# A change to a kernel

A Trainium2 kernel in Tile. Each change is traced through the code before it is run; then its result is given, and at the end why.

## The inputs

From the reference program:

~~~python
D_MODEL = 2048
BATCH = 1
SEQ = 512
DEPTH = 1
MIX_WIDTH = D_MODEL
ATTN_WIDTH = MIX_WIDTH // 2
REC_WIDTH = MIX_WIDTH - ATTN_WIDTH
N_ATTN_HEADS = 8
V_HEAD_DIM = ATTN_WIDTH // N_ATTN_HEADS
QK_NOPE_DIM = 128
QK_ROPE_DIM = 64
QK_HEAD_DIM = QK_NOPE_DIM + QK_ROPE_DIM
Q_LORA_RANK = 512
KV_LORA_RANK = 256
ROPE_THETA = 10000.0
Q_BLOCK = 128
N_REC_HEADS = 8
REC_HEAD_DIM = REC_WIDTH // N_REC_HEADS
CONV_WIDTH = 4
LRU_C = 8.0
N_PEER_HEADS = 8
PEER_TOPK = 16
N_KEYS = 128
N_EXPERTS = N_KEYS * N_KEYS
PEER_QUERY_DIM = 256
PEER_HALF = PEER_QUERY_DIM // 2
TOKEN_CHUNK = 128
EPS = 1e-6
OFF_CQ = 0
OFF_CKV = OFF_CQ + Q_LORA_RANK
OFF_KR = OFF_CKV + KV_LORA_RANK
OFF_XR = OFF_KR + QK_ROPE_DIM
OFF_YG = OFF_XR + REC_WIDTH
IN_COLS = OFF_YG + REC_WIDTH
kernel_name = "hymba_mla_rglru_peer_layer"
~~~

The reference program's inputs, by name, type and shape:

~~~text
x: float32 [1, 512, 2048]
positions: int32 [1, 512]
mix_norm_g: float32 [1, 2048]
w_in: float32 [1, 2048, 2880]
q_norm_g: float32 [1, 512]
w_uq: float32 [1, 512, 1536]
kv_norm_g: float32 [1, 256]
w_ukv: float32 [1, 256, 2048]
q_head_norm_g: float32 [1, 192]
k_head_norm_g: float32 [1, 192]
conv_w: float32 [1, 4, 1024]
conv_b: float32 [1, 1024]
w_rgate: float32 [1, 8, 128, 128]
b_rgate: float32 [1, 1024]
w_igate: float32 [1, 8, 128, 128]
b_igate: float32 [1, 1024]
lru_lambda: float32 [1, 1024]
attn_out_norm_g: float32 [1, 1024]
rec_out_norm_g: float32 [1, 1024]
w_out: float32 [1, 2048, 2048]
ffn_norm_g: float32 [1, 2048]
peer_w_q: float32 [1, 2048, 2048]
peer_keys_1: float32 [1, 8, 128, 128]
peer_keys_2: float32 [1, 8, 128, 128]
peer_u: float32 [1, 16384, 2048]
peer_v: float32 [1, 16384, 2048]
~~~

## The kernel

This version passes the check below. Parts that the changes do not touch are left out, as marked.

~~~python
import math
import numpy as np
import concourse.bass as bass
import concourse.tile as tile
from concourse import mybir
F32 = mybir.dt.float32
F32R = mybir.dt.float32r
BF = mybir.dt.bfloat16
I32 = mybir.dt.int32
U32 = mybir.dt.uint32
AF = mybir.ActivationFunctionType
OP = mybir.AluOpType
AX = mybir.AxisListType
PSUM = bass.MemoryType.PSUM
DRAM = bass.MemoryType.DRAM
S, D = 512, 2048
KT = D // 128
EPS = 1e-6
NTT = S // 128
# ... lines 20 to 25 stand in the diff
K_ID, K_PERM, K_SEL, K_SELR, K_SELK, K_IOTA, K_INVF, K_SGN, K_I16 = 0, 128, 256, 271, 286, 294, 422, 423, 424
NCST = 440
def body(tc, nc, d, dbg=None):
    v, s, g, pe, sy = nc.vector, nc.scalar, nc.gpsimd, nc.tensor, nc.sync
    stop = d.get("stop")
    stk = []
    def pool(name, bufs=1, **kw):
        cm = tc.tile_pool(name=name, bufs=bufs, **kw)
        p = cm.__enter__()
        stk.append((p, cm))
        return p
    def close(p):
        i = [q is p for q, _ in stk].index(True)
# ... lines 39 to 47 stand in the diff
    sy.dma_start(vec, d["vec"])
    ident = cst[:, K_ID:K_ID + 128]
# ... lines 50 to 76 stand in the diff
        pe.matmul(out, al, bh, start=False, stop=stop)
    def rsqrt(out, ssq, n, tmp):
# ... lines 79 to 137 stand in the diff
    krb = krd.tile([64, S], F32, name="krb")
    sy.dma_start(krb, kr[:64])
    lam = vec[:, C_LAM:C_LAM + 8]
    lt = xp.tile([128, 8, 8], F32, name="lt")
    s.activation(lt[:, 0], lam, AF.Abs)
    s.activation(lt[:, 1], lt[:, 0], AF.Exp, scale=-1.0)
    v.tensor_scalar(lt[:, 2], lt[:, 1], 2.0, None, op0=OP.add)
# ... lines 145 to 148 left out
    for n in range(17, 0, -2):
        v.tensor_tensor(lt[:, 4], lt[:, 4], lt[:, 3], op=OP.mult)
        v.tensor_scalar(lt[:, 4], lt[:, 4], 2.0 / n, None, op0=OP.add)
    v.tensor_tensor(lt[:, 4], lt[:, 4], lt[:, 2], op=OP.mult)
    v.tensor_scalar(lt[:, 5], lam, -1.0, 0.0, op0=OP.mult, op1=OP.max)
    v.tensor_tensor(lt[:, 5], lt[:, 5], lt[:, 4], op=OP.add)
    spn = xp.tile([128, 8], F32, name="spn")
# ... lines 156 to 169 stand in the diff
        pgs = []
        for i in range(2):
            h = 2 * hp + i
            ps = proj(6 + h)
            v.tensor_tensor(xpad[:, i, 3:], ps, rb, op=OP.mult)
            v.tensor_scalar(xc[:, i, :], xpad[:, i, 0:S], col(C_CW + h), col(C_CB + h), op0=OP.mult, op1=OP.add)
            for j in range(1, 4):
                v.scalar_tensor_tensor(xc[:, i, :], xpad[:, i, j:j + S], col(C_CW + 8 * j + h), xc[:, i, :],
                                       op0=OP.mult, op1=OP.add)
            pr, pi = bank(), bank()
            pe.matmul(pr, wg[:, 2 * i, :], xc[:, i, :], start=True, stop=True)
            pe.matmul(pi, wg[:, 2 * i + 1, :], xc[:, i, :], start=True, stop=True)
            pgs.append((pr, pi))
            py = proj(14 + h)
            v.tensor_tensor(yg[:, i, :], py, rb, op=OP.mult)
# ... lines 185 to 192 left out
        v.tensor_tensor(gi, gi, xc, op=OP.mult)
        v.tensor_tensor(xc, ga, ga, op=OP.mult)
        for i in range(2):
            v.scalar_tensor_tensor(th[:, i, :], xc[:, i, :], 1.0, th[:, i, :], op0=OP.add, op1=OP.mult)
        s.activation(th, th, AF.Sqrt)
        v.tensor_tensor(gi, gi, th, op=OP.mult)
        s.activation(yg, yg, AF.Gelu)
        for i in range(2):
            h = 2 * hp + i
            v.tensor_tensor_scan(xc[:, i, :], ga[:, i, :], gi[:, i, :], 0.0, op0=OP.mult, op1=OP.add)
            v.tensor_tensor(xc[:, i, :], xc[:, i, :], yg[:, i, :], op=OP.mult)
            s.activation(MBH[:, h, :], xc[:, i, :], AF.Copy, scale=col(C_GB + h))
            v.scalar_tensor_tensor(MBL[:, h, :], xc[:, i, :], col(C_GB + h), MBH[:, h, :].bitcast(F32),
                                   op0=OP.mult, op1=OP.subtract)
            if h == 0:
                s.activation(sqB, xc[:, i, :], AF.Square)
# ... lines 209 to 241 stand in the diff
            pe.matmul(ps[:, t:t + 1], sq[:, t * 128:(t + 1) * 128], ones[:, 0:1], start=True, stop=True)
        r = cp.tile([128, NTT], F32, name=name)
# ... lines 244 to 270 stand in the diff
    pos = ang.bitcast(I32)
    sy.dma_start(pos, d["pos"].to_broadcast([128, S]))
    v.tensor_copy(sinT, pos)
    v.tensor_scalar(sinT, sinT, cst[:, K_INVF:K_INVF + 1], None, op0=OP.mult)
    MAGIC = 12582912.0
    v.tensor_scalar(ang, sinT, 1.0 / (2 * math.pi), MAGIC, op0=OP.mult, op1=OP.add)
    v.tensor_scalar(ang, ang, -MAGIC, None, op0=OP.add)
    c3 = 0.00193500518798828125
    for c in (6.25, 0.03125, c3, 2 * math.pi - 6.28125 - c3):
        v.scalar_tensor_tensor(sinT, ang, -c, sinT, op0=OP.mult, op1=OP.add)
    v.tensor_scalar(sinT, sinT, 3.1415925, -3.1415925, op0=OP.min, op1=OP.max)
    s.activation(cosT, sinT, AF.Abs)
    v.tensor_scalar(cosT, cosT, -1.0, math.pi / 2, op0=OP.mult, op1=OP.add)
    s.activation(cosT, cosT, AF.Sin)
    s.activation(sinT, sinT, AF.Sin)
    v.tensor_scalar(sinT, sinT, cst[:, K_SGN:K_SGN + 1], None, op0=OP.mult)
    perm = cst[:, K_PERM:K_PERM + 128]
    def rope(out, x):
        ps = bank()
        pe.matmul(ps, perm, x, start=True, stop=True)
        v.tensor_tensor(ang, ps, sinT, op=OP.mult)
        v.tensor_tensor(out, x, cosT, op=OP.mult)
        v.tensor_tensor(out, out, ang, op=OP.add)
    kr2 = ap.tile([128, S], F32, name="qrx", bufs=2)
    sy.dma_start(kr2[0:64], krb)
    sy.dma_start(kr2[64:128], krb)
    krsq = ap.tile([128, S], F32, name="krsq")
    s.activation(krsq[:64], kr2[:64], AF.Square)
# ... lines 299 to 340 stand in the diff
                    v.tensor_scalar(t_, ps, col(C_QHN), None, op0=OP.mult)
                    tile_sq(ps, sel(i))
                    qn.append(t_)
                else:
                    t_ = ap.tile([128, S], F32, name="qrx", bufs=2)
                    v.tensor_scalar(t_, ps, col(C_QHR), None, op0=OP.mult)
                    j = 2 * (i - 4)
                    tile_sq(ps, cst[:, K_SELR + 7 - j:K_SELR + 15 - j])
# ... lines 349 to 360 stand in the diff
            kn.append(t_)
        pe.matmul(ssq[:8], cst[:64, K_SELK:K_SELK + 8], krsq[:64], start=False, stop=True)
        rr = ap.tile([128, S], F32, name="rr", bufs=1)
        rr2 = ap.tile([128, S], F32, name="sq", bufs=2)
        rsqrt(rr[:8], ssq[:8], 192, rr2[:8])
        rq = ap.tile([128, NTT, 8], F32, name="rq", bufs=2)
        pq = bank()
# ... lines 368 to 374 stand in the diff
            v.tensor_tensor(kn[i], kn[i], ps, op=OP.mult)
        for j in range(2):
            ps = bank()
            for i in range(2):
                pe.matmul(ps[i * 64:(i + 1) * 64],
                          ident[:8, 4 + 2 * j + i:5 + 2 * j + i].to_broadcast([8, 64]), rr[:8], start=True, stop=True)
# ... lines 381 to 387 stand in the diff
            P = ap.tile([128, 1280], F32, name="P", bufs=2)
            for b in range(NTT):
                n = (b + 1) * 128
                qs = slice(b * 128, (b + 1) * 128)
                ps = bank()
                pe.matmul(ps[:, :n], qn[i][:, qs], kn[i][:, :n], start=True, stop=False)
                pe.matmul(ps[:, :n], qr[i // 2][b0:b0 + 64, qs], krh[i // 2][b0:b0 + 64, :n], start=False, stop=False)
                pe.matmul(ps[:, n - 128:n], identb, maskb, start=False, stop=True)
                sm = ap.tile([128, 4], F32, name="sm", bufs=8)
                v.tensor_reduce(sm[:, 0:1], ps[:, :n], axis=AX.X, op=OP.max)
                v.tensor_scalar(sm[:, 1:2], sm[:, 0:1], rq[:, b, i:i + 1], -1.0, op0=OP.mult, op1=OP.mult)
                Pb = P[:, offs[b]:offs[b] + n]
# ... lines 400 to 405 stand in the diff
                c0 = kb * 128
                for b in range(kb, NTT):
# ... lines 408 to 416 stand in the diff
            else:
                sq = ap.tile([128, S], F32, name="sq", bufs=2)
                s.activation(sq, po, AF.Square)
# ... lines 420 to 426 stand in the diff
            close(stk[-1][0])
        return
    xgp = pool("xg")
# ... lines 430 to 439 stand in the diff
    s2 = fp.tile([128, 4 * NTT], F32, name="s2")
    r2 = fp.tile([128, NTT], F32, name="r2")
    r2t = fp.tile([128, NTT], F32, name="r2t")
    for t in range(NTT):
        for j in range(4):
            jk = bank()
            s.activation(jk, acc[:, t, j * 512:(j + 1) * 512], AF.Square, accum_out=s2[:, 4 * t + j:4 * t + j + 1])
        v.tensor_reduce(r2t[:, t:t + 1], s2[:, 4 * t:4 * t + 4], axis=AX.X, op=OP.add)
# ... lines 448 to 474 stand in the diff
        vals = []
        for hf in range(2):
# ... lines 477 to 487 stand in the diff
            for t in range(NTT):
                ts = slice(t * 128, (t + 1) * 128)
                pe.matmul(sc[:, ts], qT[:, ts], keys[:, m, :], start=True, stop=True)
# ... lines 491 to 497 stand in the diff
                v.match_replace(mr, vv[:, t, 0:8], sc[:, ts], -3e38)
                v.max(vv[:, t, 8:16], mr)
                v.max_index(ix[:, m, 8:16], vv[:, t, 8:16], mr)
            vals.append(vv)
        for t in range(NTT):
            cand = tk.tile([128, 256], F32, name="cand", bufs=2)
# ... lines 504 to 510 stand in the diff
            v.max(tv[:, h, 8:16], cand)
# ... lines 512 to 518 stand in the diff
        for sd in range(2):
            au = tk.tile([128, 128], U32, name="au")
            if sd == 0:
                v.tensor_scalar(au, tp.rearrange("p h k -> p (h k)"), 4, None, op0=OP.logical_shift_right)
            else:
                v.tensor_scalar(au, tp.rearrange("p h k -> p (h k)"), 15, None, op0=OP.bitwise_and)
            af = tk.tile([128, 128], F32, name="af")
            v.tensor_copy(af, au)
            eq = tk.tile([128, 128, 16], BF, name="eq")
            v.tensor_tensor(eq, af[:, :, None].to_broadcast([128, 128, 16]),
                            i16[:, None, :].to_broadcast([128, 128, 16]), op=OP.is_equal)
# ... lines 530 to 532 left out
            e = tk.tile([128, 128], F32, name=f"ef{sd}")
            v.tensor_reduce(e, eq, axis=AX.X, op=OP.add)
            ef.append(e)
        gg = tk.tile([128, 8, 16], F32, name="gg")
        v.tensor_tensor(gg, tv, tv[:, :, 0:1].to_broadcast([128, 8, 16]), op=OP.subtract)
        s.activation(gg, gg, AF.Exp)
        gs = tk.tile([128, 8], F32, name="gs")
        v.tensor_reduce(gs, gg, axis=AX.X, op=OP.add)
        v.reciprocal(gs, gs)
        v.tensor_tensor(gg, gg, gs[:, :, None].to_broadcast([128, 8, 16]), op=OP.mult)
        gf = gg.rearrange("p h k -> p (h k)")
        if t == 0:
            v.scalar_tensor_tensor(E0, ef[0], 128.0, ef[1], op0=OP.mult, op1=OP.add)
# ... lines 546 to 649 stand in the diff
    c = np.ascontiguousarray
    x = a["x"][0]
    o = {"xn": c(x), "xT": c(x.T.reshape(KT, 128, S).transpose(1, 0, 2)), "pos": c(a["positions"])}
    w = a["w_in"][0]
    wm = np.concatenate([w[:, :768], w[:, 832:]], axis=1)
    o["win"] = c(wm.reshape(2, 8, 128, 22, 128).transpose(3, 2, 0, 1, 4)).reshape(22, 128, 2, 1024)
    o["wkr"] = c(w[:, 768:832].reshape(KT, 128, 64).transpose(1, 0, 2)).reshape(128, 1024)
    wuq = a["w_uq"][0].reshape(4, 128, 8, 192)
    tl = []
    for hb in range(2):
        hs = range(4 * hb, 4 * hb + 4)
        m = [wuq[:, :, h, :128] for h in hs]
        m += [np.concatenate([wuq[:, :, 4 * hb + 2 * j, 128:], wuq[:, :, 4 * hb + 2 * j + 1, 128:]], axis=-1)
              for j in range(2)]
        tl.append(np.stack(m))
# ... lines 665 to 718 left out
~~~

## The check

Each version is built for the chip and then run in the instruction-level simulator with its race detector on. The run must end, and the outputs must be finite and agree with the reference within bounds. A version can fail by a data race, a semaphore race, a deadlock, NaN or inf, wrong values, a read of memory that it has not written, or a refusal by the build. The simulator fills memory that was never written with NaN and refuses most reads of bytes that still belong to an earlier tile. Tile gives a tile its slot at its first write; tiles of one tag take their slots in the order in which the code first writes them, while other ready work may be reordered; a deadlock over slots is found when the kernel is built.

## Change 1, to the kernel above

~~~diff
--- before.py
+++ after.py
@@ -20,6 +20,8 @@
 NBLK = 128
 GRP = 4
 TD = S - 128
+PARK = 40
+TPJ = 12
 C_MIX, C_QN, C_KVN, C_QHN, C_QHR, C_KHN, C_KHR = 0, 16, 20, 22, 23, 24, 25
 C_CW, C_CB, C_BR, C_BI, C_LAM, C_GA, C_GB = 26, 58, 66, 74, 82, 90, 98
 NVEC = 106
@@ -39,9 +41,12 @@
         cm = stk.pop(i)[1]
         cm.__exit__(None, None, None)
     cp = pool("const")
-    st = pool("stream")
-    bigp = pool("big")
+    base = pool("base")
     accp = pool("acc")
+    acc = accp.tile([128, NTT, D], F32, name="acc")
+    pp = pool("psum", bufs=8, space=PSUM)
+    def bank():
+        return pp.tile([128, 512], F32, name="ps")
     cst = cp.tile([128, NCST], F32, name="cst")
     sy.dma_start(cst, d["cst"])
     vec = cp.tile([128, NVEC], F32, name="vec")
@@ -50,27 +55,86 @@
     ones = cp.tile([128, 128], F32, name="ones")
     v.memset(ones, 1.0)
     identb = cp.tile([128, 128], BF, name="identb")
-    v.tensor_copy(identb, ident)
     maskb = cp.tile([128, 128], BF, name="maskb")
-    jp = cp.tile([128, 128], F32, name="jp")
-    g.iota(jp, pattern=[[1, 128]], base=0, channel_multiplier=-1, allow_small_or_imprecise_dtypes=True)
-    v.tensor_scalar(maskb, jp, 0.0, -1e30, op0=OP.is_gt, op1=OP.mult)
+    iotab = cp.tile([128, 128], BF, name="iotab")
     def col(c):
         return vec[:, c:c + 1]
-    BIGH = bigp.tile([128, KT, S], F32R, name="BIGH")
-    BIGL = bigp.tile([128, KT, S], F32R, name="BIGL")
-    acc = accp.tile([128, NTT, D], F32, name="acc")
-    def load(src, n=1024):
-        raw = st.tile([128, 1024], F32, name="raw", bufs=3)
-        sy.dma_start(raw[:, :n], src)
-        return raw
-    def split(src, n=1024):
-        raw = load(src, n)
-        hi = st.tile([128, 1024], F32R, name="hi", bufs=2)
-        lo = st.tile([128, 1024], F32R, name="lo", bufs=2)
-        s.activation(hi[:, :n], raw[:, :n], AF.Copy)
-        v.tensor_tensor(lo[:, :n], raw[:, :n], hi[:, :n].bitcast(F32), op=OP.subtract)
+    order = []
+    for m in range(6):
+        order += [("win", m, 0), ("win", m, 1)]
+    order.append(("wkr",))
+    for h in range(8):
+        order += [("win", 6 + h, 0), ("win", 6 + h, 1), ("win", 14 + h, 0), ("win", 14 + h, 1)]
+    for hb in range(2):
+        order += [("wv", hb)] + [("wuq", hb, u) for u in range(3)] + [("wuk", hb)]
+        order += [("wo", dc, 4 + u) for dc in (2 * hb, 2 * hb + 1) for u in range(4)]
+    order += [("wo", dc, u) for dc in range(4) for u in range(4)]
+    order += [("wq", m, 0, u) for m in range(16) for u in range(2)]
+    order = [(k[0], k[1], k[3]) if k[0] == "wq" else k for k in order]
+    JOBS = [("S", b) for b in range(PARK)]
+    for gi in range(PARK // GRP, NBLK // GRP + 1):
+        for i in range(GRP):
+            if gi < NBLK // GRP:
+                JOBS.append(("S", gi * GRP + i))
+            if gi > PARK // GRP:
+                JOBS.append(("V", gi - 1, i))
+    for gi in range(PARK // GRP):
+        for i in range(4):
+            JOBS.append(("V", gi, i))
+    for j in JOBS:
+        if j[0] == "S":
+            order += [("ud", j[1], 0), ("ud", j[1], 1)]
+        else:
+            order += [("vd", j[1], j[2], 0), ("vd", j[1], j[2], 1)]
+    pools = [base]
+    live = {id(base): 0}
+    limit = [0]
+    ready, nxt, used, last = {}, [0], [0], [None]
+    def unit_src(key):
+        if key[0] in ("win", "wq"):
+            return d[key[0]][key[1], :, key[2]]
+        a = d[key[0]]
+        for i in key[1:]:
+            a = a[i]
+        return a
+    def emit_next():
+        ps = pools if nxt[0] < limit[0] else pools[:1]
+        ps = [p for p in ps if live[id(p)] < 2]
+        if nxt[0] >= len(order) or not ps:
+            return False
+        key = order[nxt[0]]
+        nxt[0] += 1
+        p = min(ps, key=lambda p: live[id(p)])
+        live[id(p)] += 1
+        raw = p.tile([128, 1024], F32, name="raw", bufs=2)
+        sy.dma_start(raw, unit_src(key))
+        hi = p.tile([128, 1024], F32R, name="hi", bufs=2)
+        lo = p.tile([128, 1024], F32R, name="lo", bufs=2)
+        s.activation(hi, raw, AF.Copy)
+        v.tensor_tensor(lo, raw, hi.bitcast(F32), op=OP.subtract)
+        ready[key] = (hi, lo, p)
+        return True
+    def need(*key):
+        assert order[used[0]] == key, (order[used[0]], key)
+        if last[0] is not None:
+            live[id(last[0])] -= 1
+        while emit_next():
+            pass
+        used[0] += 1
+        hi, lo, last[0] = ready.pop(key)
         return hi, lo
+    def open_extra(name, until):
+        p = pool(name)
+        pools.append(p)
+        live[id(p)] = 0
+        limit[0] = order.index(until) if until else len(order)
+        return p
+    def close_extra(p):
+        pools.remove(p)
+        assert all(r[2] is not p for r in ready.values())
+        if last[0] is p:
+            last[0] = None
+        close(p)
     def mm3(out, ah, al, bh, bl, start, stop):
         pe.matmul(out, ah, bh, start=start, stop=False)
         pe.matmul(out, ah, bl, start=False, stop=False)
@@ -79,59 +143,65 @@
         v.tensor_scalar(tmp, ssq, 1.0 / n, EPS, op0=OP.mult, op1=OP.add)
         s.activation(tmp, tmp, AF.Sqrt)
         v.reciprocal(out, tmp)
-    pp = pool("psum", bufs=8, space=PSUM)
-    def bank():
-        return pp.tile([128, 512], F32, name="ps")
     MBp = pool("MB")
     MBH = MBp.tile([128, 8, S], F32R, name="MBH")
     MBL = MBp.tile([128, 8, S], F32R, name="MBL")
+    sqB = MBp.tile([128, S], F32, name="sqB")
+    xbig = pool("xbig")
+    XH = xbig.tile([128, KT, S], F32R, name="XH")
+    XL = xbig.tile([128, KT, S], F32R, name="XL")
+    ex = open_extra("ex0", ("wv", 0))
     xp = pool("xp")
+    sl = acc.rearrange("p t (a c) -> p (t a) c", c=512)
+    craw, kr, rb = sl[:, 0:6, :], sl[:, 6, :], sl[:, 7, :]
     for i in range(8):
-        raw = load(d["xT"][:, 2 * i:2 * i + 2, :])
+        raw = xp.tile([128, 1024], F32, name="xs", bufs=2)
+        sy.dma_start(raw, d["xT"][:, 2 * i:2 * i + 2, :])
         for j in range(2):
             k = 2 * i + j
             xs = raw[:, j * 512:(j + 1) * 512]
-            s.activation(BIGH[:, k, :], xs, AF.Copy, scale=col(C_MIX + k))
-            v.scalar_tensor_tensor(BIGL[:, k, :], xs, col(C_MIX + k), BIGH[:, k, :].bitcast(F32),
+            s.activation(XH[:, k, :], xs, AF.Copy, scale=col(C_MIX + k))
+            v.scalar_tensor_tensor(XL[:, k, :], xs, col(C_MIX + k), XH[:, k, :].bitcast(F32),
                                    op0=OP.mult, op1=OP.subtract)
-    ssx = cp.tile([128, 2 * NTT], F32, name="ssx")
+        if i in (0, 1):
+            emit_next()
+    v.tensor_copy(identb, ident)
+    v.tensor_copy(iotab, cst[:, K_IOTA:K_IOTA + 128])
+    jp = xp.tile([128, 128], F32, name="jp")
+    g.iota(jp, pattern=[[1, 128]], base=0, channel_multiplier=-1, allow_small_or_imprecise_dtypes=True)
+    v.tensor_scalar(maskb, jp, 0.0, -1e30, op0=OP.is_gt, op1=OP.mult)
+    def proj(m):
+        ps = bank()
+        for hf in range(2):
+            hi, lo = need("win", m, hf)
+            for k in range(8):
+                kk = hf * 8 + k
+                mm3(ps, hi[:, k * 128:(k + 1) * 128], lo[:, k * 128:(k + 1) * 128], XH[:, kk, :], XL[:, kk, :],
+                    kk == 0, kk == KT - 1)
+        return ps
+    ps0 = proj(0)
+    ssx = xp.tile([128, 2 * NTT], F32, name="ssx")
     for t in range(NTT):
-        sy.dma_start(acc[:, t, :], d["xn"][t * 128:(t + 1) * 128, :])
         for j in range(2):
-            jk = bank()
-            jk2 = bank()
-            s.activation(jk, acc[:, t, j * 1024:j * 1024 + 512], AF.Square, accum_out=ssx[:, 2 * t + j:2 * t + j + 1])
-            sb = xp.tile([128, 1], F32, name="sb", bufs=2)
-            s.activation(jk2, acc[:, t, j * 1024 + 512:j * 1024 + 1024], AF.Square, accum_out=sb)
-            v.tensor_tensor(ssx[:, 2 * t + j:2 * t + j + 1], ssx[:, 2 * t + j:2 * t + j + 1], sb, op=OP.add)
-    rx = cp.tile([128, NTT], F32, name="rx")
-    rt = cp.tile([128, NTT], F32, name="rt")
+            raw = xp.tile([128, 1024], F32, name="xs", bufs=2)
+            sy.dma_start(raw, d["xn"][t * 128:(t + 1) * 128, j * 1024:(j + 1) * 1024])
+            s.activation(raw, raw, AF.Square, accum_out=ssx[:, 2 * t + j:2 * t + j + 1])
+    rx = xp.tile([128, NTT], F32, name="rx")
+    rt = xp.tile([128, NTT], F32, name="rt")
     v.tensor_reduce(rt, ssx.rearrange("p (t j) -> p t j", j=2), axis=AX.X, op=OP.add)
     rsqrt(rx, rt, D, rt)
-    rb = xp.tile([128, S], F32, name="rb")
     pb = bank()
     for t in range(NTT):
         pe.matmul(pb[:, t * 128:(t + 1) * 128], rx[:, t:t + 1].to_broadcast([128, 128]), ident,
                   start=True, stop=True)
     v.tensor_copy(rb, pb)
-    def proj(m):
-        ps = bank()
-        for hf in range(2):
-            hi, lo = split(d["win"][m, :, hf])
-            for k in range(8):
-                kk = hf * 8 + k
-                mm3(ps, hi[:, k * 128:(k + 1) * 128], lo[:, k * 128:(k + 1) * 128], BIGH[:, kk, :], BIGL[:, kk, :],
-                    kk == 0, kk == KT - 1)
-        return ps
-    craw = xp.tile([128, 6, S], F32, name="craw")
     for m in range(6):
-        ps = proj(m)
+        ps = proj(m) if m else ps0
         v.tensor_tensor(craw[:, m, :], ps, rb, op=OP.mult)
-    kr = xp.tile([128, S], F32, name="kr")
     krp = bank()
-    hi, lo = split(d["wkr"])
+    hi, lo = need("wkr")
     for k in range(KT):
-        mm3(krp[:64], hi[:, k * 64:(k + 1) * 64], lo[:, k * 64:(k + 1) * 64], BIGH[:, k, :], BIGL[:, k, :],
+        mm3(krp[:64], hi[:, k * 64:(k + 1) * 64], lo[:, k * 64:(k + 1) * 64], XH[:, k, :], XL[:, k, :],
             k == 0, k == KT - 1)
     v.tensor_tensor(kr[:64], krp[:64], rb[:64], op=OP.mult)
     krd = pool("krd", space=DRAM)
@@ -156,14 +226,10 @@
     spp = xp.tile([128, 8], F32, name="spp")
     v.tensor_scalar(spn, lt[:, 5], -8.0, None, op0=OP.mult)
     v.tensor_scalar(spp, lt[:, 5], 8.0, None, op0=OP.mult)
-    sqB = MBp.tile([128, S], F32, name="sqB")
     for hp in range(4):
         xpad = xp.tile([128, 2, S + 3], F32, name="xpad", bufs=1)
         v.memset(xpad[:, :, 0:3], 0.0)
-        xc = xp.tile([128, 2, S], F32, name="xc", bufs=1)
-        ga = xp.tile([128, 2, S], F32, name="ga", bufs=1)
-        gi = xp.tile([128, 2, S], F32, name="gi", bufs=1)
-        th = xp.tile([128, 2, S], F32, name="th", bufs=1)
+        xc, ga, gi, th = (sl[:, 8 + 2 * i:10 + 2 * i, :] for i in range(4))
         yg = xp.tile([128, 2, S], F32, name="yg", bufs=1)
         wg = xp.tile([128, 4, 128], F32, name="wg", bufs=2)
         sy.dma_start(wg, d["wg"][:, hp])
@@ -209,33 +275,31 @@
             else:
                 s.activation(th[:, i, :], xc[:, i, :], AF.Square)
                 g.tensor_tensor(sqB, sqB, th[:, i, :], op=OP.add)
-    for lo_, n, cb in ((0, 4, C_QN), (4, 2, C_KVN)):
-        ps = bank()
-        for i in range(n):
-            if i % 2 == 0:
-                sq2 = xp.tile([128, 2, S], F32, name="th", bufs=1)
-            sq = sq2[:, i % 2, :]
-            s.activation(sq, craw[:, lo_ + i, :], AF.Square)
-            pe.matmul(ps, ones, sq, start=i == 0, stop=i == n - 1)
-        rcs = xp.tile([128, 2, S], F32, name="yg", bufs=1)
-        rc = rcs[:, 0, :]
-        rsqrt(rc, ps, 128 * n, rcs[:, 1, :])
-        for i in range(n):
-            c = craw[:, lo_ + i, :]
-            v.scalar_tensor_tensor(c, c, col(cb + i), rc, op0=OP.mult, op1=OP.mult)
-            s.activation(BIGH[:, lo_ + i, :], c, AF.Copy)
-            v.tensor_tensor(BIGL[:, lo_ + i, :], c, BIGH[:, lo_ + i, :].bitcast(F32), op=OP.subtract)
-    if dbg == "x":
-        for i in range(14):
-            tmp = xp.tile([128, 2, S], F32, name="th", bufs=1)[:, 0, :]
-            a, b = (BIGH[:, i, :], BIGL[:, i, :]) if i < 6 else (MBH[:, i - 6, :], MBL[:, i - 6, :])
-            v.tensor_tensor(tmp, a.bitcast(F32), b.bitcast(F32), op=OP.add)
-            sy.dma_start(d["dbg"][:, i, :], tmp)
-        while stk:
-            close(stk[-1][0])
-        return
-    close(krd)
+        if hp == 0:
+            for lo_, n, cb in ((0, 4, C_QN), (4, 2, C_KVN)):
+                ps = bank()
+                for i in range(n):
+                    sq = xp.tile([128, S], F32, name="yg2", bufs=2)
+                    s.activation(sq, craw[:, lo_ + i, :], AF.Square)
+                    pe.matmul(ps, ones, sq, start=i == 0, stop=i == n - 1)
+                rc = xp.tile([128, S], F32, name="yg2", bufs=2)
+                rc2 = xp.tile([128, S], F32, name="yg2", bufs=2)
+                rsqrt(rc, ps, 128 * n, rc2)
+                for i in range(n):
+                    c = craw[:, lo_ + i, :]
+                    v.scalar_tensor_tensor(c, c, col(cb + i), rc, op0=OP.mult, op1=OP.mult)
     close(xp)
+    close_extra(ex)
+    close(xbig)
+    cap = pool("cap")
+    CAH = cap.tile([128, 10, S], F32R, name="CAH")
+    CAL = cap.tile([128, 10, S], F32R, name="CAL")
+    for i in range(6):
+        s.activation(CAH[:, i, :], craw[:, i, :], AF.Copy)
+        v.tensor_tensor(CAL[:, i, :], craw[:, i, :], CAH[:, i, :].bitcast(F32), op=OP.subtract)
+    for t in range(NTT):
+        sy.dma_start(acc[:, t, :], d["xn"][t * 128:(t + 1) * 128, :])
+    ap = pool("attn")
     def cols_rsqrt(sq, name):
         ps = bank()
         for t in range(NTT):
@@ -244,27 +308,26 @@
         r2 = cp.tile([128, NTT], F32, name=name + "t")
         rsqrt(r, ps[:, :NTT], 1024, r2)
         return r
-    def out_proj(mh, ml, c0, r):
-        for dc in range(4):
-            pss = [bank() for _ in range(NTT)]
-            for u in range(4):
-                hi, lo = split(d["wo"][dc, c0 // 2 + u])
-                for t in range(NTT):
-                    for c in range(2):
-                        cc = 2 * u + c
-                        ts = slice(t * 128, (t + 1) * 128)
-                        mh_, ml_ = mh[:, cc, ts], ml[:, cc, ts]
-                        wh, wl = hi[:, c * 512:(c + 1) * 512], lo[:, c * 512:(c + 1) * 512]
-                        pe.matmul(pss[t], mh_, wh, start=cc == 0, stop=False)
-                        pe.matmul(pss[t], mh_, wl, start=False, stop=False)
-                        pe.matmul(pss[t], ml_, wh, start=False, stop=cc == 7)
+    OP_PS = {}
+    def out_unit(mh, ml, dc, c0, u, r):
+        if u == 0:
+            OP_PS[0] = [bank() for _ in range(NTT)]
+        pss = OP_PS[0]
+        hi, lo = need("wo", dc, c0 // 2 + u)
+        for t in range(NTT):
+            for c in range(2):
+                cc = 2 * u + c
+                ts = slice(t * 128, (t + 1) * 128)
+                mh_, ml_ = mh(cc)[:, ts], ml(cc)[:, ts]
+                wh, wl = hi[:, c * 512:(c + 1) * 512], lo[:, c * 512:(c + 1) * 512]
+                pe.matmul(pss[t], mh_, wh, start=cc == 0, stop=False)
+                pe.matmul(pss[t], mh_, wl, start=False, stop=False)
+                pe.matmul(pss[t], ml_, wh, start=False, stop=cc == 7)
+        if u == 3:
             for t in range(NTT):
                 a = acc[:, t, dc * 512:(dc + 1) * 512]
                 v.scalar_tensor_tensor(a, pss[t], r[:, t:t + 1], a, op0=OP.mult, op1=OP.add)
     rB = cols_rsqrt(sqB, "rB")
-    out_proj(MBH, MBL, 8, rB)
-    close(MBp)
-    ap = pool("attn")
     cosT = ap.tile([128, S], F32, name="cosT")
     sinT = ap.tile([128, S], F32, name="sinT")
     ang = ap.tile([128, S], F32, name="ang")
@@ -299,42 +362,38 @@
     krot = ap.tile([128, S], F32, name="krot")
     v.tensor_scalar(kr2, kr2, col(C_KHR), None, op0=OP.mult)
     rope(krot, kr2)
-    vn = ap.tile([128, NTT, 1024], F32, name="vn")
-    for nh in range(2):
-        hi, lo = split(d["wv"][nh])
+    sqA = ap.tile([128, S], F32, name="sqA")
+    scale = 192 ** -0.5
+    offs = [0, 128, 384, 768]
+    for hb in range(2):
+        vn = ap.tile([128, NTT, 512], F32, name="vn")
+        hi, lo = need("wv", hb)
         for t in range(NTT):
             ts = slice(t * 128, (t + 1) * 128)
             ps = bank()
             for k in range(2):
                 ks = slice(k * 512, (k + 1) * 512)
-                pe.matmul(ps, BIGH[:, 4 + k, ts], hi[:, ks], start=k == 0, stop=False)
-                pe.matmul(ps, BIGH[:, 4 + k, ts], lo[:, ks], start=False, stop=False)
-                pe.matmul(ps, BIGL[:, 4 + k, ts], hi[:, ks], start=False, stop=k == 1)
-            s.activation(vn[:, t, nh * 512:(nh + 1) * 512], ps, AF.Copy)
-    sqA = ap.tile([128, S], F32, name="sqA")
-    first = [True]
-    scale = 192 ** -0.5
-    for hb in range(2):
+                pe.matmul(ps, CAH[:, 4 + k, ts], hi[:, ks], start=k == 0, stop=False)
+                pe.matmul(ps, CAH[:, 4 + k, ts], lo[:, ks], start=False, stop=False)
+                pe.matmul(ps, CAL[:, 4 + k, ts], hi[:, ks], start=False, stop=k == 1)
+            s.activation(vn[:, t, :], ps, AF.Copy)
         ssq = bank()
         nsq = [0]
-        def add_sq(sq, sel):
-            pe.matmul(ssq[:8], sel, sq, start=nsq[0] == 0, stop=nsq[0] == 10)
+        def tile_sq(src, sl_):
+            sq = ap.tile([128, S], F32, name="sq", bufs=2)
+            s.activation(sq, src, AF.Square)
+            pe.matmul(ssq[:8], sl_, sq, start=nsq[0] == 0, stop=False)
             nsq[0] += 1
         def sel(i):
             return cst[:, K_SEL + 7 - i:K_SEL + 15 - i]
-        def tile_sq(src, sl):
-            sq = ap.tile([128, S], F32, name="sq", bufs=2)
-            s.activation(sq, src, AF.Square)
-            add_sq(sq, sl)
-        qn, qr, kn = [], [], []
+        qn, qr, kn, krh = [], [], [], []
         for u in range(3):
-            n = 1024
-            hi, lo = split(d["wuq"][hb, u])
+            hi, lo = need("wuq", hb, u)
             for m in range(2):
                 ps = bank()
                 for k in range(4):
                     ws = slice((m * 4 + k) * 128, (m * 4 + k + 1) * 128)
-                    mm3(ps, hi[:, ws], lo[:, ws], BIGH[:, k, :], BIGL[:, k, :], k == 0, k == 3)
+                    mm3(ps, hi[:, ws], lo[:, ws], CAH[:, k, :], CAL[:, k, :], k == 0, k == 3)
                 i = 2 * u + m
                 if i < 4:
                     t_ = ap.tile([128, S], F32, name=f"qn{i}")
@@ -349,12 +408,12 @@
                     t2 = ap.tile([128, S], F32, name=f"qr{i - 4}")
                     rope(t2, t_)
                     qr.append(t2)
-        hi, lo = split(d["wuk"][hb])
+        hi, lo = need("wuk", hb)
         for m in range(4):
             ps = bank()
             for k in range(2):
                 ws = slice((m * 2 + k) * 128, (m * 2 + k + 1) * 128)
-                mm3(ps, hi[:, ws], lo[:, ws], BIGH[:, 4 + k, :], BIGL[:, 4 + k, :], k == 0, k == 1)
+                mm3(ps, hi[:, ws], lo[:, ws], CAH[:, 4 + k, :], CAL[:, 4 + k, :], k == 0, k == 1)
             t_ = ap.tile([128, S], F32, name=f"kn{m}")
             v.tensor_scalar(t_, ps, col(C_KHN), None, op0=OP.mult)
             tile_sq(ps, sel(4 + m))
@@ -368,7 +427,6 @@
         for t in range(NTT):
             pe.transpose(pq[:, t * 8:(t + 1) * 8], rr[:8, t * 128:(t + 1) * 128], ident[:8, :8])
         v.tensor_scalar(rq, pq[:, :32].rearrange("p (t h) -> p t h", h=8), scale, None, op0=OP.mult)
-        krh = []
         for i in range(4):
             ps = bank()
             pe.matmul(ps, ident[:8, 4 + i:5 + i].to_broadcast([8, 128]), rr[:8], start=True, stop=True)
@@ -381,7 +439,6 @@
             t_ = ap.tile([128, S], F32, name=f"kr{j}")
             v.tensor_tensor(t_, krot, ps, op=OP.mult)
             krh.append(t_)
-        offs = [0, 128, 384, 768]
         for i in range(4):
             h = 4 * hb + i
             b0 = (i % 2) * 64
@@ -400,6 +457,8 @@
                 s.activation(Pb, ps[:, :n], AF.Exp, bias=sm[:, 1:2], scale=rq[:, b, i:i + 1], accum_out=sm[:, 2:3])
                 v.reciprocal(sm[:, 3:4], sm[:, 2:3])
                 v.tensor_scalar(Pb, Pb, sm[:, 3:4], None, op0=OP.mult)
+            for u in (2 * i, 2 * i + 1):
+                out_unit(lambda c: MBH[:, c, :], lambda c: MBL[:, c, :], 2 * hb + u // 4, 8, u % 4, rB)
             po = bank()
             for kb in range(NTT):
                 pt = bank()
@@ -408,9 +467,10 @@
                     pe.transpose(pt[:, b * 128:(b + 1) * 128], P[:, offs[b] + c0:offs[b] + c0 + 128], ident)
                 PT = ap.tile([128, S], F32, name="PT", bufs=3)
                 s.activation(PT[:, c0:], pt[:, c0:], AF.Copy)
-                pe.matmul(po[:, c0:], vn[:, kb, h * 128:(h + 1) * 128], PT[:, c0:], start=kb == 0, stop=kb == NTT - 1)
-            s.activation(BIGH[:, 8 + h, :], po, AF.Copy, scale=col(C_GA + h))
-            v.scalar_tensor_tensor(BIGL[:, 8 + h, :], po, col(C_GA + h), BIGH[:, 8 + h, :].bitcast(F32),
+                pe.matmul(po[:, c0:], vn[:, kb, i * 128:(i + 1) * 128], PT[:, c0:], start=kb == 0, stop=kb == NTT - 1)
+            m = 6 + h if h < 4 else h - 4
+            s.activation(CAH[:, m, :], po, AF.Copy, scale=col(C_GA + h))
+            v.scalar_tensor_tensor(CAL[:, m, :], po, col(C_GA + h), CAH[:, m, :].bitcast(F32),
                                    op0=OP.mult, op1=OP.subtract)
             if h == 0:
                 s.activation(sqA, po, AF.Square)
@@ -420,7 +480,15 @@
                 g.tensor_tensor(sqA, sqA, sq, op=OP.add)
     rA = cols_rsqrt(sqA, "rA")
     close(ap)
-    out_proj(BIGH[:, 8:16, :], BIGL[:, 8:16, :], 0, rA)
+    close(krd)
+    ex = open_extra("ex1", ("wq", 0, 0))
+    slot = lambda c: 6 + c if c < 4 else c - 4
+    for dc in range(4):
+        for u in range(4):
+            out_unit(lambda c: CAH[:, slot(c), :], lambda c: CAL[:, slot(c), :], dc, 0, u, rA)
+    close_extra(ex)
+    close(cap)
+    close(MBp)
     if dbg == "x2":
         sy.dma_start(d["dbg"].rearrange("(t p) d -> p t d", p=128), acc)
         while stk:
@@ -430,10 +498,16 @@
     xg = xgp.tile([128, D], F32, name="xg")
     W0 = xgp.tile([128, 128], F32, name="W0")
     E0 = xgp.tile([128, 128], I32, name="E0")
-    e1T = xgp.tile([128, TD], F32, name="e1T")
-    e2T = xgp.tile([128, TD], F32, name="e2T")
-    gT = xgp.tile([128, TD], F32, name="gT")
     G0 = xgp.tile([128, 128], F32, name="G0")
+    dots = xgp.tile([128, 128], F32, name="dots")
+    fbig = pool("fbig")
+    XH = fbig.tile([128, NTT, KT, 128], F32R, name="FH")
+    XL = fbig.tile([128, NTT, KT, 128], F32R, name="FL")
+    ex = open_extra("ex2", None)
+    egp = pool("eg")
+    e1T = egp.tile([128, TD], F32, name="e1T")
+    e2T = egp.tile([128, TD], F32, name="e2T")
+    g3T = egp.tile([128, 3, TD], F32, name="g3T")
     fp = pool("ffn")
     grow = fp.tile([128, D], F32, name="grow")
     sy.dma_start(grow, d["fg"].to_broadcast([128, D]))
@@ -448,27 +522,45 @@
         rsqrt(r2[:, t:t + 1], r2t[:, t:t + 1], D, r2t[:, t:t + 1])
         xn = xg if t == 0 else fp.tile([128, D], F32, name="xnat", bufs=2)
         v.scalar_tensor_tensor(xn, acc[:, t, :], r2[:, t:t + 1], grow, op0=OP.mult, op1=OP.mult)
-        ts = slice(t * 128, (t + 1) * 128)
         for kq in range(4):
             ps = bank()
             for k in range(4):
                 kk = 4 * kq + k
                 pe.transpose(ps[:, k * 128:(k + 1) * 128], xn[:, kk * 128:(kk + 1) * 128], ident)
             pv = ps.rearrange("p (k t) -> p k t", k=4)
-            hv, lv = BIGH[:, 4 * kq:4 * kq + 4, ts], BIGL[:, 4 * kq:4 * kq + 4, ts]
+            hv, lv = XH[:, t, 4 * kq:4 * kq + 4, :], XL[:, t, 4 * kq:4 * kq + 4, :]
             s.activation(hv, pv, AF.Copy)
             v.tensor_tensor(lv, pv, hv.bitcast(F32), op=OP.subtract)
     close(fp)
-    Gd = pool("Gd", space=DRAM)
     NCH = TD // 32
-    GD = Gd.tile([NCH, 128, 128, 32], F32, name="GD")
+    dr = pool("dr", space=DRAM)
+    GD = dr.tile([NCH, 128, 128, 32], F32, name="GD")
+    AD = dr.tile([PARK, 128, TD], F32, name="AD")
+    pkp = pool("park")
+    def s_matmuls(b, ps):
+        for hf in range(2):
+            hi, lo = need("ud", b, hf)
+            for k in range(8):
+                kk = hf * 8 + k
+                mm3(ps, hi[:, k * 128:(k + 1) * 128], lo[:, k * 128:(k + 1) * 128],
+                    XH[:, 1:, kk, :], XL[:, 1:, kk, :], kk == 0, kk == KT - 1)
+    parked = [0]
+    def park():
+        b = parked[0]
+        if b >= PARK:
+            return
+        parked[0] += 1
+        ps = bank()
+        s_matmuls(b, ps[:, :TD])
+        a = pkp.tile([128, TD], F32, name="pact", bufs=2)
+        s.activation(a, ps[:, :TD], AF.Gelu)
+        s.dma_start(AD[b], a)
     tk = pool("topk")
     keys = tk.tile([128, 16, 128], F32, name="keys")
     sy.dma_start(keys, d["keys"])
     VI = {}
     for t in range(NTT):
-        VI[t] = (tk.tile([128, 16], F32, name=f"dummy{t}"),
-                 tk.tile([128, 16, 16], U32, name=f"ix{t}"),
+        VI[t] = (tk.tile([128, 16, 16], U32, name=f"ix{t}"),
                  tk.tile([128, 8, 16], F32, name=f"tv{t}"),
                  tk.tile([128, 8, 16], U32, name=f"tp{t}"))
     for h in range(8):
@@ -477,11 +569,11 @@
             m = 2 * h + hf
             ps = bank()
             for uh in range(2):
-                hi, lo = split(d["wq"][m, :, uh])
+                hi, lo = need("wq", m, uh)
                 for k in range(8):
                     kk = uh * 8 + k
-                    mm3(ps, hi[:, k * 128:(k + 1) * 128], lo[:, k * 128:(k + 1) * 128], BIGH[:, kk, :], BIGL[:, kk, :],
-                        kk == 0, kk == KT - 1)
+                    mm3(ps, hi[:, k * 128:(k + 1) * 128], lo[:, k * 128:(k + 1) * 128],
+                        XH[:, :, kk, :], XL[:, :, kk, :], kk == 0, kk == KT - 1)
             qT = tk.tile([128, S], F32, name="qT", bufs=2)
             s.activation(qT, ps, AF.Copy)
             sc = bank()
@@ -491,7 +583,7 @@
             vv = tk.tile([128, NTT, 16], F32, name="vv", bufs=4)
             for t in range(NTT):
                 ts = slice(t * 128, (t + 1) * 128)
-                ix = VI[t][1]
+                ix = VI[t][0]
                 mr = tk.tile([128, 128], F32, name="mr", bufs=2)
                 v.max(vv[:, t, 0:8], sc[:, ts])
                 v.max_index(ix[:, m, 0:8], vv[:, t, 0:8], sc[:, ts])
@@ -504,7 +596,7 @@
             v.tensor_tensor(cand.rearrange("p (a b) -> p a b", b=16),
                             vals[0][:, t, :, None].to_broadcast([128, 16, 16]),
                             vals[1][:, t, None, :].to_broadcast([128, 16, 16]), op=OP.add)
-            tv, tp = VI[t][2], VI[t][3]
+            tv, tp = VI[t][1:]
             v.max(tv[:, h, 0:8], cand)
             v.max_index(tp[:, h, 0:8], tv[:, h, 0:8], cand)
             v.match_replace(cand, tv[:, h, 0:8], cand, -3e38)
@@ -512,7 +604,7 @@
             v.max_index(tp[:, h, 8:16], tv[:, h, 8:16], cand)
     i16 = cst[:, K_I16:K_I16 + 16]
     for t in range(NTT):
-        ix, tv, tp = VI[t][1:]
+        ix, tv, tp = VI[t]
         ixf = tk.tile([128, 8, 2, 16], F32, name="ixf")
         v.tensor_copy(ixf.rearrange("p h s k -> p (h s) k"), ix)
         ef = []
@@ -546,104 +638,178 @@
             v.tensor_copy(G0, gf)
         else:
             ps = bank()
-            for i, (src, dst) in enumerate(((ef[0], e1T), (ef[1], e2T), (gf, gT))):
+            c = slice((t - 1) * 128, t * 128)
+            for i, src in enumerate((ef[0], ef[1], gf)):
                 pe.transpose(ps[:, i * 128:(i + 1) * 128], src, ident)
-                v.tensor_copy(dst[:, (t - 1) * 128:t * 128], ps[:, i * 128:(i + 1) * 128])
-    if dbg == "top":
-        dt_ = tk.tile([128, 2, 128], F32, name="dt_")
-        v.tensor_copy(dt_[:, 0], E0)
-        v.tensor_copy(dt_[:, 1], G0)
-        sy.dma_start(d["dbg"], dt_)
-        while stk:
-            close(stk[-1][0])
-        return
-    iof = cst[:, K_IOTA:K_IOTA + 128]
+            v.tensor_copy(e1T[:, c], ps[:, 0:128])
+            v.tensor_copy(e2T[:, c], ps[:, 128:256])
+            rem = tk.tile([128, 128], F32, name="rem")
+            gb = tk.tile([128, 128], BF, name="gb")
+            v.tensor_copy(rem, ps[:, 256:384])
+            for i in range(3):
+                v.tensor_copy(gb, rem)
+                v.tensor_copy(g3T[:, i, c], gb)
+                if i < 2:
+                    v.tensor_tensor(rem, rem, g3T[:, i, c], op=OP.subtract)
+        park()
+        park()
+    close(tk)
+    gp = pool("gate")
     for c in range(NCH):
-        stg = tk.tile([128, 128, 32], F32, name="stg", bufs=1)
+        stg = gp.tile([128, 128, 32], F32, name="stg", bufs=1)
         for q in range(8):
             ps = bank()
             for i in range(4):
                 tt = c * 32 + q * 4 + i
-                o2 = tk.tile([128, 128], F32, name="o2", bufs=2)
-                o1 = tk.tile([128, 128], F32, name="o1", bufs=2)
-                v.tensor_scalar(o2, iof, e2T[:, tt:tt + 1], None, op0=OP.is_equal)
-                v.tensor_scalar(o1, iof, e1T[:, tt:tt + 1], gT[:, tt:tt + 1], op0=OP.is_equal, op1=OP.mult)
-                pe.matmul(ps[:, i * 128:(i + 1) * 128], o2, o1, start=True, stop=True)
+                o2 = gp.tile([128, 128], BF, name="o2", bufs=4)
+                o1 = gp.tile([128, 3, 128], BF, name="o1", bufs=4)
+                v.tensor_scalar(o2, iotab, e2T[:, tt:tt + 1], None, op0=OP.is_equal)
+                for j in range(3):
+                    v.tensor_scalar(o1[:, j], iotab, e1T[:, tt:tt + 1], g3T[:, j, tt:tt + 1],
+                                    op0=OP.is_equal, op1=OP.mult)
+                for j in range(3):
+                    pe.matmul(ps[:, i * 128:(i + 1) * 128], o2, o1[:, j], start=j == 0, stop=j == 2)
+                if (tt + 1) % TPJ == 0:
+                    park()
             s.activation(stg[:, :, q * 4:(q + 1) * 4].rearrange("p a t -> p t a"),
                          ps.rearrange("p (t a) -> p t a", t=4), AF.Copy)
-        sy.dma_start(GD[c], stg)
-    close(tk)
+        s.dma_start(GD[c], stg)
+    while parked[0] < PARK:
+        park()
+    close(gp)
+    close(pkp)
+    close(egp)
     close(pp)
     ps_s = pool("ps_s", space=PSUM)
     ps_v = pool("ps_v", space=PSUM)
     ep = pool("ep")
-    NG = NBLK // GRP
-    Pt = {}
-    Gt = {}
-    dots = ep.tile([128, 128], F32, name="dots")
-    def gather(tab, j):
-        r = ep.tile([128, D], F32, name="row", bufs=3)
-        g.indirect_dma_start(out=r, out_offset=None, in_=d[tab],
-                             in_offset=bass.IndirectOffsetOnAxis(ap=E0[:, j:j + 1], axis=0))
-        return r
-    def side(i):
-        for j in (2 * i, 2 * i + 1):
-            if j < 128:
-                r = gather("un", j)
-                v.scalar_tensor_tensor(r, r, 1.0, xg, op0=OP.mult, op1=OP.mult, accum_out=dots[:, j:j + 1])
-                if j == 127:
-                    s.activation(W0, dots, AF.Gelu)
-                    v.tensor_tensor(W0, W0, G0, op=OP.mult)
-            else:
-                j -= 128
-                r = gather("vn", j)
-                v.scalar_tensor_tensor(acc[:, 0, :], r, W0[:, j:j + 1], acc[:, 0, :], op0=OP.mult, op1=OP.add)
-    def s_block(b):
+    ctx = tc.manual_schedule()
+    ctx.__enter__()
+    Pt, Gt, At = {}, {}, {}
+    rows = {}
+    NJ = len(JOBS) - PARK
+    ng = [0, 0]
+    def gather():
+        j = ng[0]
+        if j >= 256:
+            return
+        ng[0] += 1
+        r = ep.tile([128, D], F32, name="row", bufs=2)
+        g.indirect_dma_start(out=r, out_offset=None, in_=d["un" if j < 128 else "vn"],
+                             in_offset=bass.IndirectOffsetOnAxis(ap=E0[:, j % 128:j % 128 + 1], axis=0))
+        rows[j] = r
+    def side():
+        j = ng[1]
+        if j >= 256:
+            return
+        ng[1] += 1
+        r = rows.pop(j)
+        if j < 128:
+            v.scalar_tensor_tensor(r, r, 1.0, xg, op0=OP.mult, op1=OP.mult, accum_out=dots[:, j:j + 1])
+            if j == 127:
+                s.activation(W0, dots, AF.Gelu)
+                v.tensor_tensor(W0, W0, G0, op=OP.mult)
+        else:
+            j -= 128
+            v.scalar_tensor_tensor(acc[:, 0, :], r, W0[:, j:j + 1], acc[:, 0, :], op0=OP.mult, op1=OP.add)
+        gather()
+    def gates(gi):
+        G = ep.tile([128, NCH, GRP, 32], F32, name="G", bufs=2)
+        sy.dma_start(G, GD[:, :, gi * GRP:(gi + 1) * GRP, :].rearrange("c p a t -> p c a t"))
+        Gt[gi] = G
+    pcnt = [0]
+    def gated(a, b, mid=None):
         gi, bi = divmod(b, GRP)
-        if bi == 0:
-            G = ep.tile([128, NCH, GRP, 32], F32, name="G", bufs=2)
-            sy.dma_start(G, GD[:, :, b:b + GRP, :].rearrange("c p a t -> p c a t"))
-            Gt[gi] = G
-        ps = ps_s.tile([128, TD], F32, name="pS", bufs=2)
-        for hf in range(2):
-            hi, lo = split(d["ud"][b, hf])
-            for k in range(8):
-                kk = hf * 8 + k
-                mm3(ps, hi[:, k * 128:(k + 1) * 128], lo[:, k * 128:(k + 1) * 128],
-                    BIGH[:, kk, 128:], BIGL[:, kk, 128:], kk == 0, kk == KT - 1)
-        a = ep.tile([128, TD], F32, name="act", bufs=2)
-        s.activation(a, ps, AF.Gelu)
-        v.tensor_tensor(a.rearrange("p (c t) -> p c t", t=32), a.rearrange("p (c t) -> p c t", t=32),
-                        Gt[gi][:, :, bi, :], op=OP.mult)
-        ph = ep.tile([128, TD], F32R, name="ph", bufs=2 * GRP)
-        pl = ep.tile([128, TD], F32R, name="pl", bufs=2 * GRP)
-        s.activation(ph, a, AF.Copy)
-        v.tensor_tensor(pl, a, ph.bitcast(F32), op=OP.subtract)
+        av = a.rearrange("p (c t) -> p c t", t=32)
+        v.tensor_tensor(av, av, Gt[gi][:, :, bi, :], op=OP.mult)
+        q = pcnt[0] % 8
+        pcnt[0] += 1
+        if q < 5:
+            ph, pl = XH[:, 0, 3 * q:3 * q + 3, :], XL[:, 0, 3 * q:3 * q + 3, :]
+        else:
+            ph = ep.tile([128, 3, 128], F32R, name=f"ph{q}")
+            pl = ep.tile([128, 3, 128], F32R, name=f"pl{q}")
+        a3 = a.rearrange("p (c t) -> p c t", t=128)
+        s.activation(ph, a3, AF.Copy)
+        if mid:
+            mid()
+        v.tensor_tensor(pl, a3, ph.bitcast(F32), op=OP.subtract)
         Pt[b] = (ph, pl)
-    def v_group(gi):
-        for dc in range(4):
-            ws = [split(d["vd"][gi, dc, pr]) for pr in range(GRP // 2)]
-            for t in range(3):
-                ts = slice(t * 128, (t + 1) * 128)
-                ps = ps_v.tile([128, 512], F32, name="pV", bufs=6)
-                for bi in range(GRP):
-                    ph, pl = Pt[gi * GRP + bi]
-                    hi, lo = ws[bi // 2]
-                    cs = slice((bi % 2) * 512, (bi % 2 + 1) * 512)
-                    pe.matmul(ps, ph[:, ts], hi[:, cs], start=bi == 0, stop=False)
-                    pe.matmul(ps, ph[:, ts], lo[:, cs], start=False, stop=False)
-                    pe.matmul(ps, pl[:, ts], hi[:, cs], start=False, stop=bi == GRP - 1)
-                a = acc[:, 1 + t, dc * 512:(dc + 1) * 512]
-                v.tensor_tensor(a, ps, a, op=OP.add)
-    for gi in range(NG + 1):
-        if gi < NG:
-            for bi in range(GRP):
-                s_block(gi * GRP + bi)
-                side(gi * GRP + bi)
-        if gi:
-            v_group(gi - 1)
+    debt = [0.0]
+    def pace(x):
+        debt[0] += x
+        while debt[0] >= 1:
+            debt[0] -= 1
+            side()
+    gather()
+    gather()
+    post = []
+    vs = [j[1] for j in JOBS if j[0] == "V" and j[2] == 0]
+    vnext = dict(zip(vs, vs[1:]))
+    RATE = 256.0 / (2 * NJ - 8)
+    for ji in range(PARK, len(JOBS)):
+        job = JOBS[ji]
+        if job[0] == "S":
+            b = job[1]
+            if ji == PARK:
+                gates(b // GRP)
+            if b % GRP == 1 and b + GRP < NBLK:
+                gates(b // GRP + 1)
+            ps = ps_s.tile([128, TD], F32, name="pS", bufs=2)
+            for hf in range(2):
+                hi, lo = need("ud", b, hf)
+                for k in range(8):
+                    kk = hf * 8 + k
+                    mm3(ps, hi[:, k * 128:(k + 1) * 128], lo[:, k * 128:(k + 1) * 128],
+                        XH[:, 1:, kk, :], XL[:, 1:, kk, :], kk == 0, kk == KT - 1)
+                for f in post:
+                    f()
+                post = []
+                pace(RATE)
+            def fin(ps=ps, b=b):
+                a = ep.tile([128, TD], F32, name="act", bufs=2)
+                s.activation(a, ps, AF.Gelu)
+                gated(a, b)
+            post.append(fin)
+        else:
+            _, gi, dc = job
+            gn = vnext.get(gi)
+            tail = gn is not None and gn < PARK // GRP
+            if tail and dc == 0:
+                gates(gn)
+                for b in range(gn * GRP, (gn + 1) * GRP):
+                    a = ep.tile([128, TD], F32, name="act2", bufs=4)
+                    sy.dma_start(a, AD[b])
+                    At[b] = a
+            pss = [ps_v.tile([128, 512], F32, name="pV", bufs=6) for _ in range(3)]
+            for pr in range(2):
+                hi, lo = need("vd", gi, dc, pr)
+                for t in range(3):
+                    for bj in range(2):
+                        ph, pl = Pt[gi * GRP + 2 * pr + bj]
+                        cs = slice(bj * 512, (bj + 1) * 512)
+                        pe.matmul(pss[t], ph[:, t, :], hi[:, cs], start=pr + bj == 0, stop=False)
+                        pe.matmul(pss[t], ph[:, t, :], lo[:, cs], start=False, stop=False)
+                        pe.matmul(pss[t], pl[:, t, :], hi[:, cs], start=False, stop=pr + bj == 2)
+                for f in post:
+                    f()
+                post = []
+                if tail and pr == 1:
+                    b = gn * GRP + dc
+                    gated(At.pop(b), b)
+                pace(RATE)
+            def fin(pss=pss, dc=dc):
+                for t in range(3):
+                    a = acc[:, 1 + t, dc * 512:(dc + 1) * 512]
+                    v.tensor_tensor(a, pss[t], a, op=OP.add)
+            post.append(fin)
+    for f in post:
+        f()
+    while ng[1] < 256:
+        side()
     for t in range(NTT):
         sy.dma_start(d["out"][t * 128:(t + 1) * 128, :], acc[:, t, :])
+    ctx.__exit__(None, None, None)
     while stk:
         close(stk[-1][0])
 def layout(a):
~~~

### Trace

1. Hunks in order.
- PARK=40 and TPJ=12 are added.
- `stream`/`big` are replaced by `base` (raw/hi/lo, bufs=2), `acc` is allocated early, and `pp` opens early.
- `order`, `emit_next`, `need` and `open_extra` prefetch split weights.
- XH/XL live in `xbig`; craw, kr, rb, xc, ga, gi and th become views `sl` of `acc`.
- The cq/ckv norm moves into `hp == 0`, with tag `yg2`.
- CAH/CAL have 10 slots; xn is DMAed into `acc` afterwards.
- `out_unit` is interleaved with attention, and vn is halved.
- FH/FL hold [t, kk, 128]; gates use three bf16 terms; 40 blocks are parked in DRAM `AD`.
- The last phase runs under `manual_schedule` with `JOBS`.

2. Does `order` match the calls? win 0..5, wkr, then 6+h and 14+h alternate, as the hp loop calls them. Each hb calls wv, wuq 0-2, wuk, then `("wo", 2*hb + u//4, 4 + u%4)`, the listed order. The A half uses c0=0, so u 0..3. wq keys lose the constant by `(k[0], k[1], k[3])`; `unit_src` reads key[1] and key[2]. `park` consumes ud 0..39. The assert holds.

3. Can a hi slot be taken while still needed? `need` lowers `live` for `last` only after its matmuls are coded, and `live[id(p)] < 2` matches bufs=2. A new unit therefore waits only on earlier-coded matmuls. At `close_extra(ex0)` every unit before `("wv", 0)` has been used; later ones went to `pools[:1]`. No cycle.

4. Are the `acc` views overwritten early? `sl` is [128,16,512]: craw 0-5, kr 6, rb 7, xc/ga/gi/th 8-15, disjoint. `sy.dma_start(acc[:, t, :], d["xn"]...)` follows the CAH/CAL copies of craw, so Tile sees the write after the reads. kr was copied to DRAM earlier. The normalised craw is written in hp 0 before those copies. In `yg2`, rc and rc2 take both slots; the next sq takes rc2's, and rc frees after earlier-coded vector ops. Closed.

5. CAH slots: cq 0-3, ckv 4-5. Heads 0-3 write 6-9; heads 4-7 write 0-3, after hb=1's wuq matmuls. `slot` maps c to 6+c, or c-4, consistently. vn for hb holds columns hb*512 and is indexed by i. Correct.

6. PSUM in attention: pss holds four banks from i=0 to the u=3 of i=1, while po, four pt and four ps are allocated. Would rotation stall? The existing ssq is likewise held through more than eight allocations (six projections, two ropes, four kn), so slots come from whichever are free. Four free banks suffice, since po, pt and ps release on earlier-coded work.

7. SBUF, limit 224-16 KiB, about 208 KiB.
- Const is 3,616 (padded), base 24,576, acc 32,768: 60,960.
- First phase: MB 34,816, xbig 65,536, ex0 24,576, and xp 25,536 (xs 8192, jp 512, small tiles 416, xpad 4128, yg, wg and yg2 4096 each): 211,424. It fits by about 1,400; the printed lines name no more tiles.
- Attention: 60,960 + 34,816 + cap 40,960 + ap 72,192 = 208,928.
- Top-k: 60,960 + xg 10,240 + fbig 65,536 + ex2 24,576 + eg 7,680 + park 3,072 + tk about 33,056 = 205,120.
- Last: 161,312 + ep (row 16,384, G 12,288, ph/pl 9,216, act 3,072, act2 6,144) = 208,416. All fit. SBUF pools close in reverse order; only DRAM and PSUM pools close across them.

8. Gates: iotab holds 0..127, exact in bf16. Each g3T term was rounded through `gb`, so o1 holds it exactly, and three matmuls sum with start at j=0 and stop at j=2. Each token's group finishes before the next one's start, as the Trainium skill's PSUM page requires for groups that share a bank × quadrant and each use start; that page also says matmuls complete in program order. Parks: 2*4 = 8, plus 384/12 = 32, totals 40. AD blocks 0..39 are all written.

9. `JOBS`: 40 S, then S40..43, then S44, V(10,0), S45, and so on; V(31,0..3) ends the pairs and V(0..9) follows. NJ = 216, so paced sides total 432*256/424, about 260, capped at 256; the last loop finishes any remainder.

10. Does ph/pl reuse clobber a live group? q=pcnt%8: b=40..43 take 0-3, 44..47 take 4-7. b=48 takes q=0 inside V(11,0), after V(10,3). At the tail pcnt is 88, so b=0 takes q=0 during V(31), whose blocks use 4-7. XH[:, 0, 3q:3q+3] with q≤4 ends at 15 of 16; S reads only `XH[:, 1:]`, and wq's read of t=0 is over. Each Pt exists before its V: S47's fin runs in V(10,3), before V(11,0).

11. Buffers under program order. G(12) is issued at S45, after S43's fin in S44 ended G(10). `gates(0)` at V(31,0) replaces G(30). act2's four tiles were consumed one per dc in the previous group. Row j+2 is gathered after side(j). pV uses 3 of 6 per job and its fin runs in the next; pS uses 2 banks, totalling 8. Every wait points to earlier code. GD and AD are Tile DRAM tiles, so their readers follow their writers. pV's stop at `pr + bj == 2` occurs once, last.

12. Operands: `XH[:, 1:, kk, :]` is [128,3,128] moving into 384 columns, and [128,4,128] into 512, within one bank. Whether the builder wants equal ranks is not settled by printed lines. F32R halves are written by activation and subtraction. GpSimd's compute touches only SBUF.

13. No fault found. The riskiest new access is the ph/pl reuse of XH's token-block-0 region, closed by the 8-step rotation and V-before-S order in `JOBS`. The narrowest margin is that of the first phase, about 1,400 bytes. A build refusal over space or the 3-D moving operand is the main residue; a pass is forecast.

Verdict before the run: it passes the check (chance of passing: 80 in 100).

### Result

The version passed the check.

## Why change 1 passed

A near version deadlocked:

~~~text
DeadlockException: Deadlock detected!
Tile G_12805 (needed by I-12806, InstDMACopy from kernel.py::718) is waiting for a slot of tag 'G' (without tag= or offset=, a tile's tag is its name) of pool 'ep' (bufs=2); all of that tag's slots are held by G_12522, G_12524.
Tile row_12844 (needed by I-12847, InstDMACopy from kernel.py::698) is waiting for a slot of tag 'row' (without tag= or offset=, a tile's tag is its name) of pool 'ep' (bufs=2); all of that tag's slots are held by row_12700, row_12771.
If the tiles on a line above must be live at the same time, raise bufs= for their tag or give some of them another tag.
  line 885, in kernel: with tile.TileContext(nc) as tc:
~~~

From that version to this one:

~~~diff
--- before.py
+++ after.py
@@ -745,4 +745,6 @@
     gather()
     post = []
+    vs = [j[1] for j in JOBS if j[0] == "V" and j[2] == 0]
+    vnext = dict(zip(vs, vs[1:]))
     RATE = 256.0 / (2 * NJ - 8)
     for ji in range(PARK, len(JOBS)):
@@ -750,9 +752,8 @@
         if job[0] == "S":
             b = job[1]
-            if b % GRP == 0:
-                if ji == PARK:
-                    gates(b // GRP)
-                if b + GRP < NBLK:
-                    gates(b // GRP + 1)
+            if ji == PARK:
+                gates(b // GRP)
+            if b % GRP == 1 and b + GRP < NBLK:
+                gates(b // GRP + 1)
             ps = ps_s.tile([128, TD], F32, name="pS", bufs=2)
             for hf in range(2):
@@ -773,17 +774,12 @@
         else:
             _, gi, dc = job
-            tail = gi < PARK // GRP
-            if tail and gi == 0 and dc == 0:
-                def load_parked(gj):
-                    gates(gj)
-                    for b in range(gj * GRP, (gj + 1) * GRP):
-                        a = ep.tile([128, TD], F32, name="act2", bufs=4)
-                        sy.dma_start(a, AD[b])
-                        At[b] = a
-                load_parked(0)
-                for b in range(GRP):
-                    gated(At.pop(b), b)
-            if tail and dc == 0 and gi + 1 < PARK // GRP:
-                load_parked(gi + 1)
+            gn = vnext.get(gi)
+            tail = gn is not None and gn < PARK // GRP
+            if tail and dc == 0:
+                gates(gn)
+                for b in range(gn * GRP, (gn + 1) * GRP):
+                    a = ep.tile([128, TD], F32, name="act2", bufs=4)
+                    sy.dma_start(a, AD[b])
+                    At[b] = a
             pss = [ps_v.tile([128, 512], F32, name="pV", bufs=6) for _ in range(3)]
             for pr in range(2):
@@ -799,6 +795,6 @@
                     f()
                 post = []
-                if tail and gi + 1 < PARK // GRP and pr == 1:
-                    b = (gi + 1) * GRP + dc
+                if tail and pr == 1:
+                    b = gn * GRP + dc
                     gated(At.pop(b), b)
                 pace(RATE)
~~~

The near version broke in the order of `G` loads in the last phase. `G` has `bufs=2`, and `manual_schedule` keeps each engine's work in coded order: the `raw` load that `need` codes after the `G` request stays behind it on SP, that unit's ACT copy and DVE subtraction wait for the load, and the later `fin` is coded behind these on ACT and DVE, so it cannot move ahead of the blocked request. The message fits this.

`JOBS` runs S40 to S43, then S44, V(10,0), S45. Each S block's gating sits in `fin`, queued on `post`, and runs only after the first half of the next job's matmuls. S43's `fin`, the last reader of gates 10, therefore runs inside S44.

The near version called `gates(b // GRP + 1)` under `b % GRP == 0`. Gates 10 and 11 were loaded at S40, and gates 12 was requested at the top of S44, before that `fin`. The message says the same: `G_12805` waits while `G_12522` and `G_12524` hold both slots. The release stood behind the request. That S44 is the job follows from the near version's lines: only S40 calls `gates` twice in a row, which fits the neighbouring names of the two held tiles, and the next call is at S44. The `row_12844` line is likely a knock-on, since the `side` calls that free rows are coded after the blocked `G` request.

The new test, `b % GRP == 1`, loads gates 11 at S41 and asks for gates 12 at S45, after S43's `fin`. Later, gates 13 at S49 follows S47's `fin`, which runs in V(10,3). The deciding rule, that with all of a tag's slots held one must be freed before a further request is served, comes from the message; the order comes from the code.

On a chip. No chip run of this version is shown, and a pass in the simulator leaves that open.

The trace in hindsight. Step 11 decided it: "G(12) is issued at S45, after S43's fin in S44 ended G(10)" is the very point on which the near version failed. Recounting gives the same numbers: 211,424 bytes in the first phase with about 1,400 spare, 208,416 in the last, NJ 216, 40 parked blocks, and 88 gated blocks before the tail. The result settles step 12's doubt over the three-dimensional moving operand for this build and the simulator. Step 6 rested on inferring that any free bank serves the next tile, and step 7 on left-out lines adding no tiles; the pass agrees with both.

To carry over. When work is deferred to the next job under `manual_schedule`, check for each tag that the last deferred reader of the oldest tile is coded before the request that needs its slot.
